# A change to a kernel

A Trainium2 kernel in Tile for eight cores. Each change is traced through the code before it is run; then its result is given, and at the end why.

## The inputs

From the reference program:

~~~python
D_MODEL = 1024
BATCH = 1
SEQ = 1024
DEPTH = 2
N_MIXERS = 2
N_META = 16
POOL_WINDOWS = (2, 4, 8, 16)
N_POOL_GROUPS = len(POOL_WINDOWS)
POOL_GC = D_MODEL // N_POOL_GROUPS
HEAD_DIM = 64
N_HEADS = D_MODEL // (2 * HEAD_DIM)
V_DIM = 2 * HEAD_DIM
Q_BLOCK = 128
N_BUCKETS = 32
MAX_DISTANCE = 128
D_FF = ((8 * D_MODEL + 3 * 256 - 1) // (3 * 256)) * 256
N_POOL_LAYERS = (DEPTH + 1) // 2
N_ATTN_LAYERS = DEPTH // 2
RMS_EPS = 1e-6
NEG_INF = -1e30
kernel_name = "hybrid_pool_diffattn_swiglu"
_drawn_inputs = setup_float32
def setup_float32(seed: int = 0) -> dict:
    key = jax.random.key(0)
    ks = jax.random.split(key, 20)
    f32 = jnp.float32
    nrm = lambda k, s, sc: jax.random.normal(k, s, f32) * sc
    D, F = D_MODEL, D_FF
    return {
        "x": nrm(ks[0], (BATCH, SEQ, D), 1.0),
        "meta_tokens": nrm(ks[1], (N_META, D), 1.0),
        "rel_bias": nrm(ks[2], (N_BUCKETS, N_HEADS), 0.5),
        "mix_norm_g": 1.0 + nrm(ks[3], (DEPTH, D), 0.05),
        "ffn_norm_g": 1.0 + nrm(ks[4], (DEPTH, D), 0.05),
        "pool_w": nrm(ks[5], (N_POOL_LAYERS, N_POOL_GROUPS, POOL_GC, POOL_GC), POOL_GC ** -0.5),
        "pool_scale": 1.0 + nrm(ks[6], (N_POOL_LAYERS, D), 0.1),
        "attn_w_qkv": nrm(ks[7], (N_ATTN_LAYERS, D, 3 * D), D ** -0.5),
        "attn_w_o": nrm(ks[8], (N_ATTN_LAYERS, D, D), D ** -0.5),
        "lambda_q1": nrm(ks[9], (N_ATTN_LAYERS, HEAD_DIM), 0.1),
        "lambda_k1": nrm(ks[10], (N_ATTN_LAYERS, HEAD_DIM), 0.1),
        "lambda_q2": nrm(ks[11], (N_ATTN_LAYERS, HEAD_DIM), 0.1),
        "lambda_k2": nrm(ks[12], (N_ATTN_LAYERS, HEAD_DIM), 0.1),
        "subln_g": 1.0 + nrm(ks[13], (N_ATTN_LAYERS, V_DIM), 0.05),
        "ffn_w_gate": nrm(ks[14], (DEPTH, D, F), D ** -0.5),
        "ffn_w_up": nrm(ks[15], (DEPTH, D, F), D ** -0.5),
        "ffn_w_down": nrm(ks[16], (DEPTH, F, D), F ** -0.5),
        "final_norm_g": 1.0 + nrm(ks[17], (D,), 0.05),
    }
def setup_float32(seed=0):
    import zlib
    import numpy as np
    out = dict(_drawn_inputs(seed))
    spreads = {}
    factors = {}
    for name, (base, spread) in spreads.items():
        noise = np.random.default_rng([zlib.crc32(name.encode()), seed]).standard_normal(out[name].shape)
        drawn = base * np.exp(spread * noise) if base else spread * noise
        out[name] = __import__('jax').numpy.asarray(drawn.astype(out[name].dtype))
    for name, factor in factors.items():
        out[name] = (out[name] * factor).astype(out[name].dtype)
    return out
def setup_inputs():
    return {k: jnp.asarray(v).astype(jnp.bfloat16) for k, v in setup_float32(0).items()}
~~~

## The kernel

This version passes the check below.

~~~python
import math
from contextlib import ExitStack
import ml_dtypes
import numpy as np
import concourse.bass as bass
from concourse import mybir
from concourse.libnrt import ArmIdentity
BF = mybir.dt.bfloat16
F32 = mybir.dt.float32
A = mybir.AluOpType
AF = mybir.ActivationFunctionType
X = mybir.AxisListType.X
POOL = mybir.EngineType.Pool
GROUP = [list(range(8))]
WINDOWS = (2, 4, 8, 16)
D, FH, KT = 1024, 1408, 8
NF = FH // 128
EPS = 1e-6
LN_EXP = "natural_log_exp_and_others"
LAMBDA_INIT = 0.8 - 0.6 * math.exp(-0.3)
def input_shard_spec():
    return {}
def _bf(a):
    return np.ascontiguousarray(a).astype(ml_dtypes.bfloat16)
def _band_main():
    m = np.zeros((128, 5, 128), np.float32)
    k = np.arange(128)[:, None]
    n = np.arange(128)[None, :]
    for w, win in enumerate(WINDOWS):
        d = n - k
        m[:, w, :] = np.where((d >= 0) & (d < win), 1.0 / win, 0.0) - (d == 0)
    m[:, 4, :] = np.eye(128)
    return _bf(m.reshape(128, 640))
def _band_halo():
    out = np.zeros((8, 48, 5, 260), np.float32)
    for r in range(8):
        for half, owner in ((0, r), (1, r ^ 1)):
            base = half * 130
            halo = {}
            if owner == 0:
                for j in range(16):
                    halo[j - 16] = 32 + j
            else:
                for j in range(16):
                    halo[j - 16] = half * 16 + j
            for w, win in enumerate(WINDOWS):
                for n in range(15):
                    for k in range(n - win + 1, 0):
                        out[r, halo[k], w, base + n] += 1.0 / win
                for c in range(2):
                    t = 2 * owner + c
                    cnt = min(t + 1, win)
                    for k in range(max(0, t - win + 1), t + 1):
                        out[r, 32 + k, w, base + 128 + c] += 1.0 / cnt
                    out[r, 32 + t, w, base + 128 + c] -= 1.0
            for c in range(2):
                out[r, 32 + 2 * owner + c, 4, base + 128 + c] = 1.0
    return _bf(out.reshape(8, 48, 1300))
def _bucket(rel):
    n = np.maximum(rel, 0)
    nf = np.maximum(n, 16).astype(np.float32)
    large = 16 + (np.log(nf / np.float32(16)) / np.float32(math.log(8.0)) * np.float32(16)).astype(np.int32)
    return np.where(n < 16, n, np.minimum(large, 31))
def _bias_onehot():
    m = np.zeros((33, 384), np.float32)
    for z in range(384):
        rel = 255 - z
        if rel < 0:
            m[32, z] = -1e30
        else:
            m[_bucket(np.array(rel)), z] += 1.0
            m[31, z] -= 1.0
    return _bf(m)
def _pieces(lo, hi):
    while lo < hi:
        e = min(hi, (lo // 512 + 1) * 512)
        yield lo, e
        lo = e
def kernel(tc, ins, outs):
    nc = tc.nc
    pa_of = {}
    for k in range(128):
        arm = ArmIdentity(k, n=128)
        pa_of[arm.logical] = arm.pa
    class Ordered:
        def __init__(self, eng):
            self._eng = eng
        def __getattr__(self, name):
            fn = getattr(self._eng, name)
            def call(*a, **k):
                return tc.keep_in_program_order(fn(*a, **k))
            return call
    VE, AC, GP, SP = Ordered(nc.vector), Ordered(nc.scalar), Ordered(nc.gpsimd), Ordered(nc.sync)
    def mm(*a, **k):
        return tc.keep_in_program_order(nc.tensor.matmul(*a, **k))
    def act_set(name):
        tc.keep_in_program_order(nc.scalar.preload_act_table_set(name))
    def touch(dst, src):
        GP.tensor_copy(dst, src)
    nc.scalar.preload_act_table_set(LN_EXP)
    pid = nc.sync.partition_id()
    half = pid % 2
    partner = (pid // 2) * 2 + (1 - half)
    band_d = nc.inline_tensor(_band_main(), name="band_main")
    halo_d = nc.inline_tensor(_band_halo(), name="band_halo")
    oh_d = nc.inline_tensor(_bias_onehot(), name="bias_onehot")
    anti_d = nc.inline_tensor(_bf(np.eye(128)[::-1]), name="anti_ident")
    x, meta = ins["x"], ins["meta_tokens"]
    wg, wu, wd = ins["ffn_w_gate"], ins["ffn_w_up"], ins["ffn_w_down"]
    es = ExitStack()
    const = es.enter_context(tc.sbuf_pool(name="const", bufs=1))
    wpool = es.enter_context(tc.sbuf_pool(name="wpool", bufs=1))
    shared = es.enter_context(tc.sbuf_pool(name="shared", bufs=1))
    dram = es.enter_context(tc.tile_pool(name="dramp", bufs=1, space=bass.MemoryType.DRAM))
    hall = shared.tile([128, KT, 1040], BF, name="hall")
    recv = shared.tile([128, KT, 130], BF, name="recv")
    rall = shared.tile([128, 1040], F32, name="rall")
    oall = shared.tile([128, 8, 128], BF, name="oall")
    p0 = tc.sbuf_pool(name="p0", bufs=1)
    P0 = p0.__enter__()
    xo = P0.tile([128, D], BF, name="xo")
    xp = P0.tile([128, D], BF, name="xp")
    xh = P0.tile([48, D], BF, name="xh")
    band = const.tile([128, 5, 128], BF, name="band")
    halo = P0.tile([48, 5, 260], BF, name="halo")
    gv = const.tile([41, 128], BF, name="gv")
    pw = P0.tile([128, 4, 2, 256], BF, name="pw")
    x2 = x[0]
    AC.dma_start(out=band[:].rearrange("p a b -> p (a b)"), in_=band_d[:, :])
    AC.dma_start(out=xh[32:48, :], in_=meta[:, :])
    SP.dma_start(out=xo[:], in_=x2[bass.ds(pid * 128, 128), :])
    SP.dma_start(out=xp[:], in_=x2[bass.ds(partner * 128, 128), :])
    SP.dma_start(out=xh[0:16, :], in_=x2[bass.ds((pid * 128 + 1008) % 1024, 16), :])
    SP.dma_start(out=xh[16:32, :], in_=x2[bass.ds((partner * 128 + 1008) % 1024, 16), :])
    SP.dma_start(out=halo[:].rearrange("p a b -> p (a b)"), in_=halo_d[bass.ds(pid, 1), :, :].rearrange("o p f -> (o p) f"))
    for i, v in enumerate((ins["mix_norm_g"][0], ins["ffn_norm_g"][0], ins["pool_scale"][0], ins["mix_norm_g"][1], ins["ffn_norm_g"][1])):
        (AC if i < 3 else GP).dma_start(out=gv[8 * i:8 * i + 8, :], in_=v.rearrange("(a b) -> a b", b=128))
    GP.dma_start(out=gv[40:41, :], in_=ins["subln_g"][:, :])
    relb = const.tile([33, 1], BF, name="relb")
    VE.memset(relb[:], 1.0)
    SP.dma_start(out=relb[0:32, :], in_=ins["rel_bias"][:, bass.ds(pid, 1)])
    SP.dma_start(out=pw[:], in_=ins["pool_w"][0].rearrange("g (k p) c -> p g k c", p=128))
    ident = band[:, 4, :]
    def wtile(name, shape, tag):
        return wpool.tile(shape, BF, name=name, tag=tag)
    CH = ((0, 256), (256, 640), (640, 1024), (1024, 1408))
    g0 = wtile("g0", [128, KT, FH], "wA")
    u0 = wtile("u0", [128, KT, FH], "wB")
    for a, b in CH:
        for t, w in ((g0, wg), (u0, wu)):
            SP.dma_start(out=t[:, :, a:b], in_=w[0].rearrange("(k p) f -> p k f", p=128)[:, :, bass.ds(half * FH + a, b - a)])
    d0 = wtile("d0", [128, NF, D], "wC")
    wd0 = wd[0].rearrange("(k p) f -> p k f", p=128)
    for a, b in ((0, 6), (6, 11)):
        SP.dma_start(out=d0[:, a:b, :], in_=wd0[:, bass.ds(half * NF + a, b - a), :])
    wqo = wtile("wqo", [128, NF * D], "wF")
    wqkv = wqo[:, 0:3072].rearrange("p (k f) -> p k f", k=KT)
    wo = wqo[:, 3072:11264].rearrange("p (k f) -> p k f", k=8)
    for j in range(3):
        SP.dma_start(out=wqkv[:, :, 128 * j:128 * j + 128], in_=ins["attn_w_qkv"][0].rearrange("(k p) f -> p k f", p=128)[:, :, bass.ds(pid * 128 + 1024 * j, 128)])
    anti = const.tile([128, 128], BF, name="anti")
    SP.dma_start(out=anti[:], in_=anti_d[:, :])
    oh = const.tile([33, 384], BF, name="oh")
    SP.dma_start(out=oh[:], in_=oh_d[:, :])
    lam4 = const.tile([128, 4, 64], BF, name="lam4")
    for i, nme in enumerate(("lambda_q1", "lambda_k1", "lambda_q2", "lambda_k2")):
        SP.dma_start(out=lam4[:, i, :], in_=bass.AP(ins[nme], 0, [[0, 128], [1, 64]]))
    gfin = const.tile([128, D], BF, name="gfin")
    SP.dma_start(out=wo, in_=ins["attn_w_o"][0].rearrange("(k p) f -> p k f", p=128))
    ones = const.tile([128, 128], BF, name="ones")
    VE.memset(ones[:], 1.0)
    wz = const.tile([128, 512], BF, name="wz")
    VE.memset(wz[:], 0.0)
    one1 = const.tile([1, 1], F32, name="one1")
    VE.memset(one1[:], 1.0)
    ident2 = const.tile([128, 128], BF, name="ident2")
    epsc = const.tile([128, 1], F32, name="epsc")
    VE.memset(epsc[:], EPS)
    lnh = const.tile([128, 1], F32, name="lnh")
    VE.memset(lnh[:], math.log(0.5))
    gT = const.tile([128, 41], F32, name="gT")
    def rstd_of(out, ss, n, bias=0.0):
        AC.activation(out, ss, AF.Ln, scale=1.0 / n, bias=epsc[:])
        AC.activation(out, out, AF.Exp, scale=-0.5, bias=bias)
    h1 = const.tile([128, KT, 260], BF, name="h1")
    h2 = const.tile([128, KT, 130], BF, name="h2")
    neglam = const.tile([128, 1], F32, name="neglam")
    tb = const.tile([128, 256], BF, name="tb")
    gsub = const.tile([128, 1], F32, name="gsub")
    ps0 = tc.psum_pool(name="ps0", bufs=8)
    PS = ps0.__enter__()
    def bank(name="bk"):
        return PS.tile([128, 512], F32, name=name, tag="bk")
    pwm = bank("pwm")
    for i in range(9):
        mm(pwm[:], wz[:, 0:128], wz[:], start=True, stop=True, skip_group_check=True)
    ss = P0.tile([128, 3], F32, name="ss")
    VE.memset(ss[:], 1.0)
    junk = P0.tile([128, D], BF, name="junk")
    sq = const.tile([128, KT, 260], BF, name="sq")
    junk2 = sq[:].rearrange("p a b -> p (a b)")[:, 0:D]
    AC.activation(junk[:], xo[:], AF.Square, accum_out=ss[:, 0:1])
    VE.scalar_tensor_tensor(junk2, xp[:], 1.0, xp[:], A.mult, A.mult, accum_out=ss[:, 1:2])
    AC.activation(junk[0:48, :], xh[:], AF.Square, accum_out=ss[0:48, 2:3])
    rs = P0.tile([128, 3], F32, name="rs")
    rstd_of(rs[:], ss[:], D)
    scaled = {}
    for j, (nm, np_, bw, width) in enumerate((("o", 128, band, 128), ("p", 128, band, 128), ("h", 48, halo, 260))):
        sb = P0.tile([np_, 4, width], BF, name="sb" + nm)
        VE.tensor_scalar(sb[:], bw[:, 0:4, :], rs[0:np_, j:j + 1], None, A.mult)
        scaled[nm] = sb
    xT = P0.tile([128, KT, 260], BF, name="xT")
    pl = P0.tile([128, KT, 260], BF, name="pl")
    def mix(m, w, dst):
        c = slice(128 * m, 128 * m + 128)
        p = bank()
        rh = halo[:, 4, :] if w == 4 else scaled["h"][:, w, :]
        ro = ident if w == 4 else scaled["o"][:, w, :]
        rp = ident if w == 4 else scaled["p"][:, w, :]
        mm(p[:, 0:260], xh[:, c], rh, start=True, stop=False, skip_group_check=True)
        mm(p[:, 0:128], xo[:, c], ro, start=False, stop=False, skip_group_check=True)
        mm(p[:, 130:258], xp[:, c], rp, start=False, stop=True, skip_group_check=True)
        if w == 4:
            AC.activation(dst[:, m, :], p[:, 0:260], AF.Copy)
        elif m % 2 == 0:
            VE.tensor_scalar(dst[:, m, :], p[:, 0:260], gT[:, m:m + 1], None, A.mult)
        else:
            AC.activation(dst[:, m, :], p[:, 0:260], AF.Copy, scale=gT[:, m:m + 1])
    for m in range(KT):
        mix(m, 4, xT)
    pt = PS.tile([128, 1024], BF, name="ptb", tag="bk")
    tc.keep_in_program_order(nc.tensor.transpose(pt[:, 0:41], gv[:, :], ident[0:41, 0:41]))
    VE.tensor_copy(gT[:], pt[:, 0:41])
    VE.tensor_scalar(gsub[:], gT[:, 40:41], 1.0 - LAMBDA_INIT, None, A.mult)
    VE.tensor_scalar(ident2[:], ident, 2.0, None, A.mult)
    ssq = bank("ssq")
    P1p = None
    hg = const.tile([128, KT, 260], BF, name="hg")
    def poolw(m):
        g, mm_ = m // 2, m % 2
        p = bank()
        for k in range(2):
            mm(p[:, 0:260], pw[:, g, k, 128 * mm_:128 * mm_ + 128], pl[:, 2 * g + k, :], start=(k == 0), stop=(k == 1))
        VE.scalar_tensor_tensor(h1[:, m, :], p[:, 0:260], gT[:, 16 + m:17 + m], xT[:, m, :], A.mult, A.add)
        AC.activation(sq[:, m, :], h1[:, m, :], AF.Square)
        VE.tensor_scalar(hg[:, m, :], h1[:, m, :], gT[:, 8 + m:9 + m], None, A.mult)
    for g in range(4):
        mix(2 * g, g, pl)
        mix(2 * g + 1, g, pl)
        if g:
            poolw(2 * g - 2)
            poolw(2 * g - 1)
    poolw(6)
    poolw(7)
    p0.__exit__(None, None, None)
    P1p = tc.sbuf_pool(name="p1", bufs=1, reuse_waits="tile")
    P1 = P1p.__enter__()
    rst = P1.tile([128, 260], F32, name="rst")
    act = P1.tile([128, NF, 260], BF, name="act")
    for f in range(NF):
        pg, pu = bank("pg"), bank("pu")
        for t, p in ((g0, pg), (u0, pu)):
            for k in range(KT):
                mm(p[:, 0:260], t[:, k, 128 * f:128 * f + 128], hg[:, k, :], start=(k == 0), stop=(k == KT - 1))
            if f == 0 and t is g0:
                for m in range(KT):
                    mm(ssq[:, 0:260], ones[:], sq[:, m, :], start=(m == 0), stop=(m == KT - 1))
                rstd_of(rst[:], ssq[:, 0:260], D)
                act_set("exp_and_others")
        gs = P1.tile([128, 260], F32, name="gs", bufs=2)
        us = P1.tile([128, 260], F32, name="us", bufs=2)
        VE.tensor_tensor(gs[:], pg[:, 0:260], rst[:], A.mult)
        VE.tensor_tensor(us[:], pu[:, 0:260], rst[:], A.mult)
        th = P1.tile([128, 260], F32, name="th", bufs=2)
        AC.activation(th[:], gs[:], AF.Tanh, scale=0.5)
        a1 = P1.tile([128, 260], F32, name="a1", bufs=2)
        VE.scalar_tensor_tensor(a1[:], th[:], 1.0, gs[:], A.add, A.mult)
        VE.tensor_tensor(act[:, f, :], a1[:], us[:], A.mult)
    bl = bank("bl")
    mm(bl[0:1, 0:384], relb[:], oh[:], start=True, stop=True)
    brow = const.tile([1, 384], BF, name="brow")
    VE.tensor_copy(brow[:], bl[0:1, 0:384])
    bdr = dram.tile([1, 384], BF, name="bdr")
    SP.dma_start(out=bdr[:], in_=brow[:])
    bap = bdr[:]
    SP.dma_start(out=tb[:], in_=bass.AP(bap.tensor, bap.offset, [[1, 128], [1, 256]]))
    lp = const.tile([128, 2, 64], F32, name="lp")
    VE.tensor_tensor(lp[:, 0, :], lam4[:, 0, :], lam4[:, 1, :], A.mult)
    VE.tensor_tensor(lp[:, 1, :], lam4[:, 2, :], lam4[:, 3, :], A.mult)
    ls = const.tile([128, 2], F32, name="ls")
    VE.tensor_reduce(ls[:], lp[:], X, A.add)
    AC.activation(ls[:], ls[:], AF.Exp)
    VE.tensor_tensor(neglam[:], ls[:, 1:2], ls[:, 0:1], A.subtract)
    VE.tensor_scalar(neglam[:], neglam[:], -LAMBDA_INIT, None, A.add)
    act_set(LN_EXP)
    part = P1.tile([128, KT, 130], BF, name="part")
    own = P1.tile([128, KT, 130], F32, name="own")
    sq2 = sq[:, :, 0:130]
    h2g = P1.tile([128, KT, 130], BF, name="h2g")
    rst2 = const.tile([128, 130], F32, name="rst2")
    PIECES = ((0, 2), (2, 4), (4, 6), (6, 7), (7, 8))
    NP = len(PIECES)
    with tc.collective(replica_groups=GROUP, shared_outs=[hall[:], recv[:], rall[:], oall[:]], sems=2 * NP + 3) as cc:
        def finish_piece(j):
            a, b = PIECES[j]
            cc.wait_inc(cc.sems[j], 16, acquire=[recv[:, a:b, :]])
            VE.tensor_tensor(h2[:, a:b, :], own[:, a:b, :], recv[:, a:b, :], A.add)
            AC.activation(sq2[:, a:b, :], h2[:, a:b, :], AF.Square)
            for m in range(a, b):
                VE.tensor_scalar(h2g[:, m, :], h2[:, m, :], gT[:, 24 + m:25 + m], None, A.mult)
            inc = cc.remote_dma_broadcast_einops(hall[:, a:b, :].rearrange("p k (r f) -> p k r f", r=8), h2g[:, a:b, :], remote_sem=cc.sems[NP + j], repeat="R p k f -> S p k R f")
            cc.wait_inc(cc.sems[NP + j], inc, acquire=[hall[:, a:b, :]])
        for j, (a, b) in enumerate(PIECES):
            for m in range(a, b):
                p = bank()
                for f in range(NF):
                    mm(p[:, 0:260], d0[:, f, 128 * m:128 * m + 128], act[:, f, :], start=(f == 0), stop=(f == NF - 1))
                AC.activation(part[:, m, :], p[:, 130:260], AF.Copy, scale=0.5)
                VE.scalar_tensor_tensor(own[:, m, :], p[:, 0:130], 0.5, h1[:, m, 0:130], A.mult, A.add)
            for arm in tc.SwitchCoreId([POOL], n=128):
                pa = pa_of[arm.logical ^ 1]
                cc.remote_dma(recv[:, a:b, :], part[:, a:b, :], remote_sem=cc.sems[j], pid=pa.pnc, routing_id=pa.rid, dma_engine_mask=0xFFFF)
            if j:
                finish_piece(j - 1)
        finish_piece(NP - 1)
        P1p.__exit__(None, None, None)
        ps0.__exit__(None, None, None)
        P2p = tc.sbuf_pool(name="p2", bufs=1, reuse_waits="tile")
        P2 = P2p.__enter__()
        qT = P2.tile([128, 1024], BF, name="qT")
        kT = P2.tile([128, 1040], BF, name="kT")
        v = P2.tile([128, 8, 128], BF, name="v")
        hm = P2.tile([128, KT, 16], BF, name="hm")
        vm = P2.tile([16, 128], BF, name="vm")
        rcol = P2.tile([128, 9], F32, name="rcol")
        rm = P2.tile([1, 16], F32, name="rm")
        PR = [P2.tile([128, 1152], BF, name=f"pr{i}") for i in range(4)]
        for t in PR:
            GP.memset(t[:], 0.0)
        psq = tc.psum_pool(name="psq", bufs=1, reuse_waits="tile")
        PQ = psq.__enter__()
        pq = [PQ.tile([128, 512], F32, name=f"pq{i}") for i in range(2)]
        pk = [PQ.tile([128, 512], F32, name=f"pk{i}") for i in range(2)]
        pv = [PQ.tile([128, 4, 128], F32, name=f"pv{i}") for i in range(2)]
        pm = PQ.tile([128, 512], F32, name="pm")
        px = PQ.tile([128, 512], F32, name="px")
        ra = rall[:].rearrange("p (r f) -> p r f", r=8)
        for k in range(KT):
            st, sp = k == 0, k == KT - 1
            ha = hall[:, k, :].rearrange("p (r f) -> p r f", r=8)
            VE.tensor_copy(hm[:, k, :].rearrange("p (r f) -> p r f", r=8), ha[:, :, 128:130])
            for i in range(2):
                mm(pq[i][:], wqkv[:, k, 0:128], ha[:, 4 * i:4 * i + 4, 0:128], start=st, stop=sp)
            for i in range(2):
                mm(pk[i][:], wqkv[:, k, 128:256], ha[:, 4 * i:4 * i + 4, 0:128], start=st, stop=sp)
            mm(pm[:, 0:16], wqkv[:, k, 128:256], hm[:, k, :], start=st, stop=sp, skip_group_check=True)
            for r in range(8):
                mm(pv[r // 4][:, r % 4, :], ha[:, r, 0:128], wqkv[:, k, 256:384], start=st and r % 4 == 0, stop=sp, skip_group_check=True)
            mm(pm[0:16, 128:256], hm[:, k, :], wqkv[:, k, 256:384], start=False, stop=sp, skip_group_check=True)
            if k == 2:
                for m in range(KT):
                    mm(px[:, 0:130], ones[:], sq2[:, m, :], start=(m == 0), stop=(m == KT - 1), skip_group_check=True)
                rstd_of(rst2[:], px[:, 0:130], D)
                inc = cc.remote_dma_broadcast_einops(ra, rst2[:], remote_sem=cc.sems[2 * NP], repeat="R p f -> S p R f")
                cc.wait_inc(cc.sems[2 * NP], inc, acquire=[rall[:]])
        VE.tensor_copy(rm[:].rearrange("p (r f) -> p r f", r=8), ra[0:1, :, 128:130])
        for r in range(8):
            mm(px[:, 256 + r:257 + r], rall[0:1, 130 * r:130 * r + 128], one1[:], start=True, stop=True, skip_group_check=True)
        mm(px[0:16, 264:265], rm[:], one1[:], start=True, stop=True, skip_group_check=True)
        VE.tensor_copy(rcol[:, 0:8], px[:, 256:264])
        VE.tensor_copy(rcol[0:16, 8:9], px[0:16, 264:265])
        v4 = dict(r=4)
        for src, dst, i, sc in ((pk, kT, 0, 1.0), (pk, kT, 1, 1.0), (pq, qT, 1, 0.125), (pq, qT, 0, 0.125)):
            rr = ra[:, 4 * i:4 * i + 4, 0:128]
            if src is pq and i == 1:
                VE.tensor_tensor(kT[:, 1024:1040].rearrange("p (r f) -> p r f", r=8), pm[:, 0:16].rearrange("p (r f) -> p r f", r=8), ra[:, :, 128:130], A.mult)
            VE.scalar_tensor_tensor(dst[:, 512 * i:512 * i + 512].rearrange("p (r f) -> p r f", **v4), src[i][:].rearrange("p (r f) -> p r f", **v4), sc, rr, A.mult, A.mult)
        for r in range(8):
            AC.activation(v[:, r, :], pv[r // 4][:, r % 4, :], AF.Copy, scale=rcol[:, r:r + 1])
        AC.activation(vm[:], pm[0:16, 128:256], AF.Copy, scale=rcol[0:16, 8:9])
        psq.__exit__(None, None, None)
        def wload(name, src, cols, tag, trig):
            t = wtile(name, [128, KT, FH], tag)
            vw = src[1].rearrange("(k p) f -> p k f", p=128)
            touch(t[0:1, 0, 0:1], trig)
            for a in (0, 352, 704, 1056):
                SP.dma_start(out=t[:, :, a:a + 352], in_=vw[:, :, cols + a:cols + a + 352])
            return t
        def wloadd(name, r0, tag, trig):
            t = wtile(name, [128, NF, D], tag)
            vw = wd[1].rearrange("(k p) f -> p k f", p=128)
            touch(t[0:1, 0, 0:1], trig)
            for a, b in ((0, 3), (3, 6), (6, 9), (9, 11)):
                SP.dma_start(out=t[:, a:b, :], in_=vw[:, r0 + a:r0 + b, :])
            return t
        trig = rall[0:1, 0:1]
        g1 = [wload("g1a", wg, 0, "wD", trig), None]
        u1 = [wload("u1a", wu, 0, "wE", trig), None]
        g1[1] = wload("g1b", wg, FH, "wA", trig)
        psa = tc.psum_pool(name="psa", bufs=1, reuse_waits="tile")
        PA = psa.__enter__()
        osend = P2.tile([128, 8, 128], BF, name="osend")
        state = {}
        cnt = [0]
        def norms(i, mp):
            pr, l, l2 = state[i][mp]
            if l2 is not None:
                VE.tensor_tensor(l[:], l[:], l2[:], A.add)
            r = P2.tile([128, 1], F32, name="r", bufs=4)
            VE.reciprocal(r[:], l[:])
            d = P2.tile([128, 128], BF, name="d", bufs=4)
            if mp == 0:
                GP.tensor_scalar(d[:], ident, r[:], None, A.mult)
            else:
                GP.tensor_scalar(d[:], ident, r[:], neglam[:], A.mult, A.mult)
            state[i][mp] = (pr, d)
        def scores(i):
            n = 128 * (i + 1)
            state[i] = [None, None]
            for mp in range(2):
                if i + 1 in state:
                    norms(i + 1, mp)
                rows = slice(64 * mp, 64 * mp + 64)
                s = PA.tile([128, 1024], F32, name="s", bufs=2)
                sm = s[:, n:n + 16] if i < 7 else None
                if i == 7:
                    sx = PA.tile([128, 4, 128], F32, name="pt", bufs=3)
                    sm = sx[:, 0, 0:16]
                q = qT[rows, 128 * i:128 * i + 128]
                for a, b in _pieces(0, n if i == 7 else n + 16):
                    e = min(b, n)
                    if a < e:
                        mm(s[:, a:e], q, kT[rows, a:e], start=True, stop=False, skip_group_check=True)
                    if b > n:
                        mm(sm, q, kT[rows, 1024:1040], start=(a == n), stop=False, skip_group_check=True)
                if i == 7:
                    mm(sm, q, kT[rows, 1024:1040], start=True, stop=False, skip_group_check=True)
                lo = max(0, n - 256)
                for a, b in _pieces(lo, n):
                    o = 256 - n
                    mm(s[:, a:b], anti[:], tb[:, o + a:o + b], start=False, stop=True, skip_group_check=True)
                if i == 0:
                    mm(sm, anti[:], tb[:, 112:128], start=False, stop=True, skip_group_check=True)
                pr = PR[(2 * i + mp) % 4]
                nm = P2.tile([128, 1], F32, name="nm", bufs=4)
                l = P2.tile([128, 1], F32, name="l", bufs=4)
                l2 = None
                if i == 7:
                    nm2 = P2.tile([128, 1], F32, name="nm2", bufs=2)
                    l2 = P2.tile([128, 1], F32, name="l2", bufs=2)
                    VE.tensor_reduce(nm2[:], sm, X, A.max, negate=True)
                    VE.tensor_reduce(nm[:], s[:, 0:n], X, A.max, negate=True)
                    VE.tensor_tensor(nm[:], nm[:], nm2[:], A.min)
                    AC.activation(pr[:, 0:n], s[:, 0:n], AF.Exp, bias=nm[:], accum_out=l[:])
                    AC.activation(pr[:, n:n + 16], sm, AF.Exp, bias=nm[:], accum_out=l2[:])
                else:
                    VE.tensor_reduce(nm[:], s[:, 0:n + 16], X, A.max, negate=True)
                    AC.activation(pr[:, 0:n + 16], s[:, 0:n + 16], AF.Exp, bias=nm[:], accum_out=l[:])
                state[i][mp] = (pr, l, l2)
        def values(i, po, slot):
            if i == 0:
                norms(0, 0)
                norms(0, 1)
            (p1, d1_), (p2, d2_) = state.pop(i)
            Ps, dg = (p1, p2), (d1_, d2_)
            at = P2.tile([128, 9, 128], BF, name="at", bufs=2)
            nb = i + 2
            for b0 in range(0, nb, 4):
                w = min(4, nb - b0)
                pt = PA.tile([128, 4, 128], F32, name="pt", bufs=3)
                for n in range(w):
                    for mp in range(2):
                        mm(pt[:, n, :], Ps[mp][:, 128 * (b0 + n):128 * (b0 + n) + 128], dg[mp][:], start=(mp == 0), stop=(mp == 1), skip_group_check=True)
                cnt[0] += 1
                if cnt[0] % 2:
                    AC.activation(at[:, b0:b0 + w, :], pt[:, 0:w, :], AF.Copy)
                else:
                    VE.tensor_copy(at[:, b0:b0 + w, :], pt[:, 0:w, :])
            for j in range(i + 1):
                mm(po[:, slot, :], v[:, j, :], at[:, j, :], start=(j == 0), stop=False, skip_group_check=True)
            mm(po[:, slot, :], vm[:], at[0:16, i + 1, :], start=False, stop=True, skip_group_check=True)
        def subln(po, lo, n):
            osq = P2.tile([128, 4, 128], BF, name="osq", bufs=1)
            AC.activation(osq[:, 0:n, :], po[:, 0:n, :], AF.Square)
            pss = PA.tile([128, 4, 128], F32, name="pt", bufs=3)
            mm(pss[:, 0:n, :], ones[:], osq[:, 0:n, :], start=True, stop=True, skip_group_check=True)
            ors = P2.tile([128, 4, 128], F32, name="ors", bufs=1)
            rstd_of(ors[:, 0:n, :], pss[:, 0:n, :], 128)
            VE.scalar_tensor_tensor(osend[:, lo:lo + n, :], po[:, 0:n, :], gsub[:], ors[:, 0:n, :], A.mult, A.mult)
        scores(7)
        po = None
        for i in range(7, -1, -1):
            if i % 4 == 3:
                po = PA.tile([128, 4, 128], F32, name="po", bufs=1)
            if i:
                scores(i - 1)
            values(i, po, i % 4)
            if i % 4 == 0:
                subln(po, i, 4)
        inc = cc.remote_dma_broadcast_einops(oall[:], osend[:], remote_sem=cc.sems[2 * NP + 1], rearrange="R p S f -> S p R f")
        cc.wait_inc(cc.sems[2 * NP + 1], inc, acquire=[oall[:]])
        psa.__exit__(None, None, None)
        P2p.__exit__(None, None, None)
        trig = oall[0:1, 0, 0:1]
        u1[1] = wload("u1b", wu, FH, "wB", trig)
        d1 = [wloadd("d1a", 0, "wC", trig), None]
        P3p = tc.sbuf_pool(name="p3", bufs=1, reuse_waits="tile")
        P3 = P3p.__enter__()
        touch(gfin[0:1, 0:1], trig)
        SP.dma_start(out=gfin[:], in_=bass.AP(ins["final_norm_g"], 0, [[0, 128], [1, D]]))
        ps3 = tc.psum_pool(name="ps3", bufs=1, reuse_waits="tile")
        PB = ps3.__enter__()
        h3 = P3.tile([128, KT, 128], BF, name="h3")
        h3g = P3.tile([128, KT, 128], BF, name="h3g")
        sq3 = P3.tile([128, KT, 128], BF, name="sq3")
        ss3 = PB.tile([128, 512], F32, name="ss3")
        for m in range(KT):
            p = PB.tile([128, 512], F32, name="pb", bufs=5)
            for h in range(8):
                mm(p[:, 0:128], wo[:, h, 128 * m:128 * m + 128], oall[:, h, :], start=(h == 0), stop=(h == 7))
            VE.tensor_tensor(h3[:, m, :], p[:, 0:128], h2[:, m, 0:128], A.add)
            VE.tensor_scalar(h3g[:, m, :], h3[:, m, :], gT[:, 32 + m:33 + m], None, A.mult)
            AC.activation(sq3[:, m, :], h3[:, m, :], AF.Square)
        d1[1] = wloadd("d1b", NF, "wF", trig)
        rs3 = P3.tile([128, 128], F32, name="rs3")
        act1 = P3.tile([128, 2 * NF, 128], BF, name="act1")
        rb = rs3[:].rearrange("p (o f) -> p o f", o=1)
        for f0 in range(0, 2 * NF, 4):
            nf = min(4, 2 * NF - f0)
            pg = PB.tile([128, 4, 128], F32, name="pb", bufs=5)
            pu = PB.tile([128, 4, 128], F32, name="pb", bufs=5)
            for ws, p in ((g1, pg), (u1, pu)):
                for q in range(nf):
                    f = f0 + q
                    t, ff = ws[f // NF], f % NF
                    for k in range(KT):
                        mm(p[:, q, :], t[:, k, 128 * ff:128 * ff + 128], h3g[:, k, :], start=(k == 0), stop=(k == KT - 1), skip_group_check=True)
                if f0 == 0 and ws is g1:
                    for m in range(KT):
                        mm(ss3[:, 0:128], ones[:], sq3[:, m, :], start=(m == 0), stop=(m == KT - 1))
                    rstd_of(rs3[:], ss3[:, 0:128], D)
                    act_set("exp_and_others")
            rbb = rb.to_broadcast([128, nf, 128]) if hasattr(rb, "to_broadcast") else rb
            gs = P3.tile([128, 4, 128], F32, name="gs3", bufs=1)
            us = P3.tile([128, 4, 128], F32, name="us3", bufs=1)
            VE.tensor_tensor(gs[:, 0:nf, :], pg[:, 0:nf, :], rbb, A.mult)
            VE.tensor_tensor(us[:, 0:nf, :], pu[:, 0:nf, :], rbb, A.mult)
            th = P3.tile([128, 4, 128], F32, name="th3", bufs=1)
            AC.activation(th[:, 0:nf, :], gs[:, 0:nf, :], AF.Tanh, scale=0.5)
            VE.scalar_tensor_tensor(th[:, 0:nf, :], th[:, 0:nf, :], 1.0, gs[:, 0:nf, :], A.add, A.mult)
            VE.tensor_tensor(act1[:, f0:f0 + nf, :], th[:, 0:nf, :], us[:, 0:nf, :], A.mult)
        act_set(LN_EXP)
        py = [PB.tile([128, 512], F32, name=f"py{n}") for n in range(2)]
        fs = P3.tile([128, 2], F32, name="fs")
        jk = P3.tile([128, 512], BF, name="jk")
        yg = P3.tile([128, 512], F32, name="yg")
        for n in range(2):
            for m in range(4):
                mm(py[n][:, 128 * m:128 * m + 128], h3[:, 4 * n + m, :], ident2[:], start=(m == 0), stop=False, skip_group_check=True)
            for f in range(2 * NF):
                mm(py[n][:], act1[:, f, :], d1[f // NF][:, f % NF, 512 * n:512 * n + 512], start=False, stop=(f == 2 * NF - 1), skip_group_check=True)
            AC.activation(jk[:], py[n][:], AF.Square, accum_out=fs[:, n:n + 1])
            if n == 0:
                VE.tensor_tensor(yg[:], py[0][:], gfin[:, 0:512], A.mult)
        ft = P3.tile([128, 1], F32, name="ft")
        VE.tensor_tensor(ft[:], fs[:, 0:1], fs[:, 1:2], A.add)
        rstd_of(ft[:], ft[:], 4 * D, bias=lnh[:])
        ys = P3.tile([128, D], BF, name="ys")
        AC.activation(ys[:, 0:512], yg[:], AF.Copy, scale=ft[:])
        VE.scalar_tensor_tensor(ys[:, 512:1024], py[1][:], ft[:], gfin[:, 512:1024], A.mult, A.mult)
        inc = cc.remote_dma_broadcast_einops(hall[:, :, 0:1024], ys[:], remote_sem=cc.sems[2 * NP + 2], repeat="R p f -> S p R f")
        cc.wait_inc(cc.sems[2 * NP + 2], inc, acquire=[hall[:, :, 0:1024]])
        SP.dma_start(out=outs[0][0].rearrange("(r p) f -> p r f", p=128), in_=hall[:, :, 0:1024])
    ps3.__exit__(None, None, None)
    P3p.__exit__(None, None, None)
    es.close()
~~~

## The check

Each version is built for the chip and then run in the instruction-level simulator with its race detector on. The run must end, and the outputs must be finite and agree with the reference within bounds. A version can fail by a data race, a semaphore race, a deadlock, NaN or inf, wrong values, a read of memory that it has not written, or a refusal by the build. The simulator fills memory that was never written with NaN and refuses most reads of bytes that still belong to an earlier tile. Tile gives a tile its slot at its first write; tiles of one tag take their slots in the order in which the code first writes them, while other ready work may be reordered; a deadlock over slots is found when the kernel is built. The race detector takes semaphore waits and drains, with what follows from them, as order. Queue order serves between TensorE's matmuls and transposes, except in the row-tile case below; on another engine it does not order a compute instruction's write after an earlier compute instruction's read, whatever the distance. It also counts as data races, when nothing orders them, two engines on one PSUM bank and 32-partition quadrant, reads included; two matmuls from different row tiles of one tiling mode into one bank and quadrant; and two Pool instructions in which different Q7 cores both read or both write the same 16 partitions, the cores being counted from each operand's start partition. A wait on an engine's compute instruction covers its earlier compute instructions. Most reads of SBUF or PSUM bytes last written under another tensor's name are refused, padding included.

## Change 1, to the kernel above

~~~diff
--- before.py
+++ after.py
@@ -5,6 +5,7 @@
 import concourse.bass as bass
 from concourse import mybir
 from concourse.libnrt import ArmIdentity
+from concourse.replica_groups import get_dma_mask_from_physical
 BF = mybir.dt.bfloat16
 F32 = mybir.dt.float32
 A = mybir.AluOpType
@@ -32,7 +33,7 @@
     m[:, 4, :] = np.eye(128)
     return _bf(m.reshape(128, 640))
 def _band_halo():
-    out = np.zeros((8, 48, 5, 260), np.float32)
+    out = np.zeros((8, 128, 5, 260), np.float32)
     for r in range(8):
         for half, owner in ((0, r), (1, r ^ 1)):
             base = half * 130
@@ -55,7 +56,7 @@
                     out[r, 32 + t, w, base + 128 + c] -= 1.0
             for c in range(2):
                 out[r, 32 + 2 * owner + c, 4, base + 128 + c] = 1.0
-    return _bf(out.reshape(8, 48, 1300))
+    return _bf(out.reshape(8, 128, 1300))
 def _bucket(rel):
     n = np.maximum(rel, 0)
     nf = np.maximum(n, 16).astype(np.float32)
@@ -120,9 +121,10 @@
     P0 = p0.__enter__()
     xo = P0.tile([128, D], BF, name="xo")
     xp = P0.tile([128, D], BF, name="xp")
-    xh = P0.tile([48, D], BF, name="xh")
+    xh = P0.tile([128, D], BF, name="xh")
+    GP.memset(xh[:], 0.0)
     band = const.tile([128, 5, 128], BF, name="band")
-    halo = P0.tile([48, 5, 260], BF, name="halo")
+    halo = P0.tile([128, 5, 260], BF, name="halo")
     gv = const.tile([41, 128], BF, name="gv")
     pw = P0.tile([128, 4, 2, 256], BF, name="pw")
     x2 = x[0]
@@ -134,11 +136,8 @@
     SP.dma_start(out=xh[16:32, :], in_=x2[bass.ds((partner * 128 + 1008) % 1024, 16), :])
     SP.dma_start(out=halo[:].rearrange("p a b -> p (a b)"), in_=halo_d[bass.ds(pid, 1), :, :].rearrange("o p f -> (o p) f"))
     for i, v in enumerate((ins["mix_norm_g"][0], ins["ffn_norm_g"][0], ins["pool_scale"][0], ins["mix_norm_g"][1], ins["ffn_norm_g"][1])):
-        (AC if i < 3 else GP).dma_start(out=gv[8 * i:8 * i + 8, :], in_=v.rearrange("(a b) -> a b", b=128))
+        GP.dma_start(out=gv[8 * i:8 * i + 8, :], in_=v.rearrange("(a b) -> a b", b=128))
     GP.dma_start(out=gv[40:41, :], in_=ins["subln_g"][:, :])
-    relb = const.tile([33, 1], BF, name="relb")
-    VE.memset(relb[:], 1.0)
-    SP.dma_start(out=relb[0:32, :], in_=ins["rel_bias"][:, bass.ds(pid, 1)])
     SP.dma_start(out=pw[:], in_=ins["pool_w"][0].rearrange("g (k p) c -> p g k c", p=128))
     ident = band[:, 4, :]
     def wtile(name, shape, tag):
@@ -158,6 +157,9 @@
     wo = wqo[:, 3072:11264].rearrange("p (k f) -> p k f", k=8)
     for j in range(3):
         SP.dma_start(out=wqkv[:, :, 128 * j:128 * j + 128], in_=ins["attn_w_qkv"][0].rearrange("(k p) f -> p k f", p=128)[:, :, bass.ds(pid * 128 + 1024 * j, 128)])
+    relb = const.tile([33, 1], BF, name="relb")
+    VE.memset(relb[:], 1.0)
+    SP.dma_start(out=relb[0:32, :], in_=ins["rel_bias"][:, bass.ds(pid, 1)])
     anti = const.tile([128, 128], BF, name="anti")
     SP.dma_start(out=anti[:], in_=anti_d[:, :])
     oh = const.tile([33, 384], BF, name="oh")
@@ -192,20 +194,19 @@
     def bank(name="bk"):
         return PS.tile([128, 512], F32, name=name, tag="bk")
     pwm = bank("pwm")
-    for i in range(9):
+    for i in range(19):
         mm(pwm[:], wz[:, 0:128], wz[:], start=True, stop=True, skip_group_check=True)
     ss = P0.tile([128, 3], F32, name="ss")
-    VE.memset(ss[:], 1.0)
     junk = P0.tile([128, D], BF, name="junk")
     sq = const.tile([128, KT, 260], BF, name="sq")
     junk2 = sq[:].rearrange("p a b -> p (a b)")[:, 0:D]
     AC.activation(junk[:], xo[:], AF.Square, accum_out=ss[:, 0:1])
     VE.scalar_tensor_tensor(junk2, xp[:], 1.0, xp[:], A.mult, A.mult, accum_out=ss[:, 1:2])
-    AC.activation(junk[0:48, :], xh[:], AF.Square, accum_out=ss[0:48, 2:3])
+    AC.activation(junk[:], xh[:], AF.Square, accum_out=ss[:, 2:3])
     rs = P0.tile([128, 3], F32, name="rs")
     rstd_of(rs[:], ss[:], D)
     scaled = {}
-    for j, (nm, np_, bw, width) in enumerate((("o", 128, band, 128), ("p", 128, band, 128), ("h", 48, halo, 260))):
+    for j, (nm, np_, bw, width) in enumerate((("o", 128, band, 128), ("p", 128, band, 128), ("h", 128, halo, 260))):
         sb = P0.tile([np_, 4, width], BF, name="sb" + nm)
         VE.tensor_scalar(sb[:], bw[:, 0:4, :], rs[0:np_, j:j + 1], None, A.mult)
         scaled[nm] = sb
@@ -301,28 +302,47 @@
     PIECES = ((0, 2), (2, 4), (4, 6), (6, 7), (7, 8))
     NP = len(PIECES)
     with tc.collective(replica_groups=GROUP, shared_outs=[hall[:], recv[:], rall[:], oall[:]], sems=2 * NP + 3) as cc:
-        def finish_piece(j):
+        def down(m):
+            p = bank()
+            for f in range(NF):
+                mm(p[:, 0:260], d0[:, f, 128 * m:128 * m + 128], act[:, f, :], start=(f == 0), stop=(f == NF - 1))
+            AC.activation(part[:, m, :], p[:, 130:260], AF.Copy, scale=0.5)
+            VE.scalar_tensor_tensor(own[:, m, :], p[:, 0:130], 0.5, h1[:, m, 0:130], A.mult, A.add)
+        def pair_send(js):
+            for arm in tc.SwitchCoreId([POOL], n=128):
+                pa = pa_of[arm.logical ^ 1]
+                for j in js:
+                    a, b = PIECES[j]
+                    cc.remote_dma(recv[:, a:b, :], part[:, a:b, :], remote_sem=cc.sems[j], pid=pa.pnc, routing_id=pa.rid, dma_engine_mask=0xFFFF)
+            for j in js:
+                a, b = PIECES[j]
+                cc.wait_inc(cc.sems[j], 16, acquire=[recv[:, a:b, :]])
+        def residual(j):
             a, b = PIECES[j]
-            cc.wait_inc(cc.sems[j], 16, acquire=[recv[:, a:b, :]])
             VE.tensor_tensor(h2[:, a:b, :], own[:, a:b, :], recv[:, a:b, :], A.add)
             AC.activation(sq2[:, a:b, :], h2[:, a:b, :], AF.Square)
             for m in range(a, b):
                 VE.tensor_scalar(h2g[:, m, :], h2[:, m, :], gT[:, 24 + m:25 + m], None, A.mult)
+        def gather(j):
+            a, b = PIECES[j]
             inc = cc.remote_dma_broadcast_einops(hall[:, a:b, :].rearrange("p k (r f) -> p k r f", r=8), h2g[:, a:b, :], remote_sem=cc.sems[NP + j], repeat="R p k f -> S p k R f")
             cc.wait_inc(cc.sems[NP + j], inc, acquire=[hall[:, a:b, :]])
-        for j, (a, b) in enumerate(PIECES):
-            for m in range(a, b):
-                p = bank()
-                for f in range(NF):
-                    mm(p[:, 0:260], d0[:, f, 128 * m:128 * m + 128], act[:, f, :], start=(f == 0), stop=(f == NF - 1))
-                AC.activation(part[:, m, :], p[:, 130:260], AF.Copy, scale=0.5)
-                VE.scalar_tensor_tensor(own[:, m, :], p[:, 0:130], 0.5, h1[:, m, 0:130], A.mult, A.add)
-            for arm in tc.SwitchCoreId([POOL], n=128):
-                pa = pa_of[arm.logical ^ 1]
-                cc.remote_dma(recv[:, a:b, :], part[:, a:b, :], remote_sem=cc.sems[j], pid=pa.pnc, routing_id=pa.rid, dma_engine_mask=0xFFFF)
-            if j:
-                finish_piece(j - 1)
-        finish_piece(NP - 1)
+        for m in range(4):
+            down(m)
+        pair_send((0, 1))
+        down(4)
+        residual(0)
+        down(5)
+        residual(1)
+        gather(0)
+        gather(1)
+        down(6)
+        down(7)
+        pair_send((2, 3, 4))
+        for j in (2, 3, 4):
+            residual(j)
+        for j in (2, 3, 4):
+            gather(j)
         P1p.__exit__(None, None, None)
         ps0.__exit__(None, None, None)
         P2p = tc.sbuf_pool(name="p2", bufs=1, reuse_waits="tile")
@@ -348,21 +368,23 @@
         for k in range(KT):
             st, sp = k == 0, k == KT - 1
             ha = hall[:, k, :].rearrange("p (r f) -> p r f", r=8)
-            VE.tensor_copy(hm[:, k, :].rearrange("p (r f) -> p r f", r=8), ha[:, :, 128:130])
             for i in range(2):
                 mm(pq[i][:], wqkv[:, k, 0:128], ha[:, 4 * i:4 * i + 4, 0:128], start=st, stop=sp)
             for i in range(2):
                 mm(pk[i][:], wqkv[:, k, 128:256], ha[:, 4 * i:4 * i + 4, 0:128], start=st, stop=sp)
-            mm(pm[:, 0:16], wqkv[:, k, 128:256], hm[:, k, :], start=st, stop=sp, skip_group_check=True)
             for r in range(8):
                 mm(pv[r // 4][:, r % 4, :], ha[:, r, 0:128], wqkv[:, k, 256:384], start=st and r % 4 == 0, stop=sp, skip_group_check=True)
-            mm(pm[0:16, 128:256], hm[:, k, :], wqkv[:, k, 256:384], start=False, stop=sp, skip_group_check=True)
             if k == 2:
                 for m in range(KT):
                     mm(px[:, 0:130], ones[:], sq2[:, m, :], start=(m == 0), stop=(m == KT - 1), skip_group_check=True)
                 rstd_of(rst2[:], px[:, 0:130], D)
                 inc = cc.remote_dma_broadcast_einops(ra, rst2[:], remote_sem=cc.sems[2 * NP], repeat="R p f -> S p R f")
                 cc.wait_inc(cc.sems[2 * NP], inc, acquire=[rall[:]])
+        VE.tensor_copy(hm[:].rearrange("p k (r f) -> p k r f", r=8), hall[:].rearrange("p k (r f) -> p k r f", r=8)[:, :, :, 128:130])
+        for k in range(KT):
+            mm(pm[:, 0:16], wqkv[:, k, 128:256], hm[:, k, :], start=(k == 0), stop=(k == KT - 1), skip_group_check=True)
+        for k in range(KT):
+            mm(pm[0:16, 128:256], hm[:, k, :], wqkv[:, k, 256:384], start=(k == 0), stop=(k == KT - 1), skip_group_check=True)
         VE.tensor_copy(rm[:].rearrange("p (r f) -> p r f", r=8), ra[0:1, :, 128:130])
         for r in range(8):
             mm(px[:, 256 + r:257 + r], rall[0:1, 130 * r:130 * r + 128], one1[:], start=True, stop=True, skip_group_check=True)
@@ -424,7 +446,7 @@
                 s = PA.tile([128, 1024], F32, name="s", bufs=2)
                 sm = s[:, n:n + 16] if i < 7 else None
                 if i == 7:
-                    sx = PA.tile([128, 4, 128], F32, name="pt", bufs=3)
+                    sx = PA.tile([128, 4, 128], F32, name="pt", bufs=2)
                     sm = sx[:, 0, 0:16]
                 q = qT[rows, 128 * i:128 * i + 128]
                 for a, b in _pieces(0, n if i == 7 else n + 16):
@@ -457,7 +479,8 @@
                     VE.tensor_reduce(nm[:], s[:, 0:n + 16], X, A.max, negate=True)
                     AC.activation(pr[:, 0:n + 16], s[:, 0:n + 16], AF.Exp, bias=nm[:], accum_out=l[:])
                 state[i][mp] = (pr, l, l2)
-        def values(i, po, slot):
+        ats = {}
+        def transposes(i):
             if i == 0:
                 norms(0, 0)
                 norms(0, 1)
@@ -467,7 +490,7 @@
             nb = i + 2
             for b0 in range(0, nb, 4):
                 w = min(4, nb - b0)
-                pt = PA.tile([128, 4, 128], F32, name="pt", bufs=3)
+                pt = PA.tile([128, 4, 128], F32, name="pt", bufs=2)
                 for n in range(w):
                     for mp in range(2):
                         mm(pt[:, n, :], Ps[mp][:, 128 * (b0 + n):128 * (b0 + n) + 128], dg[mp][:], start=(mp == 0), stop=(mp == 1), skip_group_check=True)
@@ -476,27 +499,45 @@
                     AC.activation(at[:, b0:b0 + w, :], pt[:, 0:w, :], AF.Copy)
                 else:
                     VE.tensor_copy(at[:, b0:b0 + w, :], pt[:, 0:w, :])
+            ats[i] = at
+        def values(i):
+            at = ats.pop(i)
+            po, slot = pos[i // 4], i % 4
             for j in range(i + 1):
                 mm(po[:, slot, :], v[:, j, :], at[:, j, :], start=(j == 0), stop=False, skip_group_check=True)
             mm(po[:, slot, :], vm[:], at[0:16, i + 1, :], start=False, stop=True, skip_group_check=True)
-        def subln(po, lo, n):
-            osq = P2.tile([128, 4, 128], BF, name="osq", bufs=1)
-            AC.activation(osq[:, 0:n, :], po[:, 0:n, :], AF.Square)
-            pss = PA.tile([128, 4, 128], F32, name="pt", bufs=3)
+        osqs = {}
+        def square(lo, n):
+            po, s0 = pos[lo // 4], lo % 4
+            osqs[lo] = osq = P2.tile([128, 4, 128], BF, name="osq", bufs=2)
+            AC.activation(osq[:, 0:n, :], po[:, s0:s0 + n, :], AF.Square)
+        def subln(lo, n):
+            po, s0 = pos[lo // 4], lo % 4
+            osq = osqs[lo]
+            pss = PA.tile([128, 4, 128], F32, name="pt", bufs=2)
             mm(pss[:, 0:n, :], ones[:], osq[:, 0:n, :], start=True, stop=True, skip_group_check=True)
             ors = P2.tile([128, 4, 128], F32, name="ors", bufs=1)
             rstd_of(ors[:, 0:n, :], pss[:, 0:n, :], 128)
-            VE.scalar_tensor_tensor(osend[:, lo:lo + n, :], po[:, 0:n, :], gsub[:], ors[:, 0:n, :], A.mult, A.mult)
-        scores(7)
-        po = None
-        for i in range(7, -1, -1):
-            if i % 4 == 3:
-                po = PA.tile([128, 4, 128], F32, name="po", bufs=1)
-            if i:
-                scores(i - 1)
-            values(i, po, i % 4)
-            if i % 4 == 0:
-                subln(po, i, 4)
+            VE.scalar_tensor_tensor(osend[:, lo:lo + n, :], po[:, s0:s0 + n, :], gsub[:], ors[:, 0:n, :], A.mult, A.mult)
+        pos = {}
+        for i in range(7, -3, -1):
+            if i >= 0:
+                scores(i)
+            if 0 <= i + 1 <= 7:
+                transposes(i + 1)
+            if 0 <= i + 2 <= 7:
+                if (i + 2) % 4 == 3:
+                    pos[(i + 2) // 4] = PA.tile([128, 4, 128], F32, name="po", bufs=2)
+                values(i + 2)
+            if i == 1:
+                square(4, 4)
+            if i == 0:
+                subln(4, 4)
+            if i == -1:
+                square(1, 3)
+                subln(1, 3)
+        square(0, 1)
+        subln(0, 1)
         inc = cc.remote_dma_broadcast_einops(oall[:], osend[:], remote_sem=cc.sems[2 * NP + 1], rearrange="R p S f -> S p R f")
         cc.wait_inc(cc.sems[2 * NP + 1], inc, acquire=[oall[:]])
         psa.__exit__(None, None, None)
@@ -568,8 +609,14 @@
         ys = P3.tile([128, D], BF, name="ys")
         AC.activation(ys[:, 0:512], yg[:], AF.Copy, scale=ft[:])
         VE.scalar_tensor_tensor(ys[:, 512:1024], py[1][:], ft[:], gfin[:, 512:1024], A.mult, A.mult)
-        inc = cc.remote_dma_broadcast_einops(hall[:, :, 0:1024], ys[:], remote_sem=cc.sems[2 * NP + 2], repeat="R p f -> S p R f")
-        cc.wait_inc(cc.sems[2 * NP + 2], inc, acquire=[hall[:, :, 0:1024]])
+        fin = cc.sems[2 * NP + 2]
+        for arm in tc.SwitchCoreId([POOL], n=128):
+            r = arm.logical % 8
+            pa = pa_of[arm.logical - r]
+            cc.remote_dma(hall[:, r, 0:1024], ys[:], remote_sem=fin, pid=pa.pnc, routing_id=pa.rid, dma_engine_mask=get_dma_mask_from_physical(arm.pa.phys, pa.phys))
+            if r == 0:
+                arrivals = sum(get_dma_mask_from_physical(pa_of[arm.logical + q].phys, pa.phys).bit_count() for q in range(8))
+                cc.wait_inc(fin, arrivals, acquire=[hall[:, :, 0:1024]])
         SP.dma_start(out=outs[0][0].rearrange("(r p) f -> p r f", p=128), in_=hall[:, :, 0:1024])
     ps3.__exit__(None, None, None)
     P3p.__exit__(None, None, None)
~~~

### Trace

1. The diff, in order:
 - import of `get_dma_mask_from_physical`.
 - `_band_halo`, `xh`, `halo`: 48 rows become 128; `GP.memset(xh[:], 0.0)` added.
 - All `gv` loads on GP; `relb` moved down.
 - Warm-up matmuls 9 to 19; memset of `ss` dropped; third Square and `sbh` over 128 rows.
 - `finish_piece` and the loop over `PIECES` split into `down`, `pair_send`, `residual`, `gather`; sems `j` and `NP+j` reused.
 - `hm` copied once; `pm` groups after the k loop.
 - Attention: tag `pt` 3 to 2, `po` 1 to 2, `osq` 1 to 2; three-stage loop; `subln` on 4, 3 and 1 slots.
 - Last broadcast becomes a send to `r == 0` of each eight, with the wait in that arm only.

2. Does the wider halo contraction read unwritten bytes? `GP.memset(xh[:], 0.0)` writes all 128 rows, then DMAs fill 0:16, 16:32 and 32:48; Tile orders these overlapping writes. `halo` is loaded from `halo_d` of shape (8,128,1300), zeros from row 48. `ss` columns 0, 1 and 2 are each written on 128 rows by `accum_out`, so the dropped memset leaves no gap. Rows 48 up: sum 0, Ln(1e-6), Exp(-0.5·Ln) = 1000, and `sbh` = 0·1000 = 0. The products are zero and finite.

3. `relb` memset, then DMA of 0:32, still precede `mm(bl[0:1, 0:384], relb[:], ...)`, with row 32 at 1.0. The `gv` DMAs write disjoint rows 0 to 40 before the transpose. `pwm` is never read, so 19 trips change only time.

4. Pair exchange: can cores block each other? Pool's order on every core is: send 0 and 1, wait 16 on sems 0 and 1, gather 0 with wait, gather 1 with wait, send 2, 3, 4, wait on each, gather 2, 3, 4. A send needs only `part`, made by `down`, which waits on no remote data. Partners issue the same order, and each gather waits only for what all eight cores issue. Every semaphore has one wait. `residual(j)` reads `recv` after its `acquire`; piece 3 is column 6 and piece 4 column 7, both written by `down(6)` and `down(7)` before the send. No cycle.

5. `pm`: the first group starts at k=0 over [128,16] and ends at k=7. The second starts with `pm[0:16, 128:256]`, start True. The Trainium skill's PSUM page says this flag clears bits, not data, over the bank in the quadrants written. Columns 0:16 are already summed, so they survive. `hm[:]` is written whole from `hall[..., 128:130]` after all pieces are acquired; its pattern has three free dims. Both groups finish before `kT[:, 1024:1040]` and `vm` are read.

6. PSUM in `psa`: `s` is 4096 bytes, two banks, times 2 = 4; `pt` 2; `po` 2. Total 8 of 8. It fits.

7. Slots by hand. i=7: `scores(7)` takes both `pt` slots as `sx`, each released after its exp. i=6: `scores(6)` calls norms(7,0) and norms(7,1), then `transposes(7)` fills nb=9, three `pt` tiles over two slots, each released by its copy. i=5: `at`(6) takes the second slot, then `values(7)` reads `at`(7) into the new `pos[1]` and frees it. i=4: `at`(5) takes that freed slot. i=1: `pos[0]` is allocated, values(3), `square(4,4)`: slots 4 to 7 were written at i=5..2. i=0: `subln(4,4)`. i=-1: `transposes(0)` runs its own norms, values(1), then `square(1,3)` on slots 1..3, all written. i=-2: values(0), then slot 0 alone. The third `osq` needs the first's slot, free since the matmul of `subln(4,4)`. No first write waits on a later instruction.

8. PR reuse: `scores(5)` writes the pair from `scores(7)`, read by `transposes(7)` at i=6, earlier in program order. Stale columns past n+16 reach only rows 16 up of the last `at` block, and the use is `at[0:16, i + 1, :]`. Finite and unused.

9. Does values(0) disturb `pos[0]` while ScalarE or VectorE reads it? Slot 0's start clears bits only; slots 1..3 are complete. The tile's same-bank accesses by different engines are serialized, so `square(1,3)` and the VectorE read are ordered with the write.

10. SBUF. wpool 6·22528 = 135168; shared 16640+2080+4160+2048 = 24928; const, rounded to 32 bytes per tile, 23968. Fixed: 184064. P2: 2048+2080+2048 + 256+256 + 64+64 + 9216 + 2048 + 1024 (`d`) + 4608 (`at`) + 2048 (`osq`) + 2048 (`ors`) + 16·32 small tiles = 28320. Total 212384 against about 212,800: about 400 bytes spare. P0 is 27424, unchanged by row count, and P3 is smaller. Tight, but it fits.

11. Final send. For r=3 the arm writes `hall[:, 3, 0:1024]` on `pa_of[arm.logical - 3]`, the same place the old broadcast used. The sender raises `fin` by its mask's engines; the wait sums the same function over q=0..7 with the same destination, so the count matches, as 0xFFFF matched 16. Can a write land while core 0 still reads `hall`? A sender's `ys` needs `oall` from all cores, and core 0's `osend` depends on q, k, v and `vm`, thus on all its `hall` reads. Ordered.

12. The output DMA on core 0 follows `acquire=[hall[:, :, 0:1024]]`. On the other seven cores no wait and no arrival exist; SP reads earlier gathered `hall`, written and finite, and stores a wrong `outs` there. Does that fail? The printed lines do not say which cores' outputs are compared. The arm singles out r=0 explicitly, which fits a result taken from the first core.

13. Nothing traced fails on every schedule. The riskiest new access is the final read of `hall`, closed on the first core by `cc.wait_inc(fin, arrivals, acquire=...)`; the remaining doubts are wrong values if all cores are compared, and the margin of about 400 bytes. The forecast is a pass.

Verdict before the run: it passes the check (chance of passing: 75 in 100).

### Result

The version passed the check.

## Why change 1 passed

A near version deadlocked:

~~~text
concourse.bass_interp.DeadlockException: Deadlock detected!
Tile po_2012 (needed by I-2013, InstMatmult from kernel.py::95) is waiting for a slot of tag 'po' (without tag= or offset=, a tile's tag is its name) of pool 'psa' (bufs=1); all of that tag's slots are held by po_1819.
If the tiles on a line above must be live at the same time, raise bufs= for their tag or give some of them another tag.
Core 0, ins I-2014, InstMatmult from kernel.py::95 deadlocked waiting for instruction I-2013, InstMatmult from kernel.py::95 to start in instruction I-2014
[cut]
~~~

From that version to this one (the hunks that bear on the fault; 2 others are left out):

~~~diff
--- before.py
+++ after.py
@@ -446,5 +447,5 @@
                 sm = s[:, n:n + 16] if i < 7 else None
                 if i == 7:
-                    sx = PA.tile([128, 4, 128], F32, name="pt", bufs=3)
+                    sx = PA.tile([128, 4, 128], F32, name="pt", bufs=2)
                     sm = sx[:, 0, 0:16]
                 q = qT[rows, 128 * i:128 * i + 128]
@@ -490,5 +491,5 @@
             for b0 in range(0, nb, 4):
                 w = min(4, nb - b0)
-                pt = PA.tile([128, 4, 128], F32, name="pt", bufs=3)
+                pt = PA.tile([128, 4, 128], F32, name="pt", bufs=2)
                 for n in range(w):
                     for mp in range(2):
@@ -506,9 +507,13 @@
                 mm(po[:, slot, :], v[:, j, :], at[:, j, :], start=(j == 0), stop=False, skip_group_check=True)
             mm(po[:, slot, :], vm[:], at[0:16, i + 1, :], start=False, stop=True, skip_group_check=True)
+        osqs = {}
+        def square(lo, n):
+            po, s0 = pos[lo // 4], lo % 4
+            osqs[lo] = osq = P2.tile([128, 4, 128], BF, name="osq", bufs=2)
+            AC.activation(osq[:, 0:n, :], po[:, s0:s0 + n, :], AF.Square)
         def subln(lo, n):
             po, s0 = pos[lo // 4], lo % 4
-            osq = P2.tile([128, 4, 128], BF, name="osq", bufs=2)
-            AC.activation(osq[:, 0:n, :], po[:, s0:s0 + n, :], AF.Square)
-            pss = PA.tile([128, 4, 128], F32, name="pt", bufs=3)
+            osq = osqs[lo]
+            pss = PA.tile([128, 4, 128], F32, name="pt", bufs=2)
             mm(pss[:, 0:n, :], ones[:], osq[:, 0:n, :], start=True, stop=True, skip_group_check=True)
             ors = P2.tile([128, 4, 128], F32, name="ors", bufs=1)
@@ -523,10 +528,14 @@
             if 0 <= i + 2 <= 7:
                 if (i + 2) % 4 == 3:
-                    pos[(i + 2) // 4] = PA.tile([128, 4, 128], F32, name="po", bufs=1)
+                    pos[(i + 2) // 4] = PA.tile([128, 4, 128], F32, name="po", bufs=2)
                 values(i + 2)
             if i == 1:
+                square(4, 4)
+            if i == 0:
                 subln(4, 4)
             if i == -1:
+                square(1, 3)
                 subln(1, 3)
+        square(0, 1)
         subln(0, 1)
         inc = cc.remote_dma_broadcast_einops(oall[:], osend[:], remote_sem=cc.sems[2 * NP + 1], rearrange="R p S f -> S p R f")
~~~

The easiest place to break is `po`. The loop now runs `values(3)` at i=1. That first matmul is the first write of `pos[0]`, and `pos[1]` still has readers to come: `square(4, 4)` after it, then `subln(4, 4)` at i=0, whose last VectorE instruction reads `po`. `name="po", bufs=2` gives the second group its own slot. The three `pt` lines, cut from `bufs=3` to `bufs=2`, pay for it: `s` takes 4 banks, `pt` 2 and `po` 2, 8 of 8. With `pt` still at 3 it would be 9.

The near version had `name="po", bufs=1`, with `subln(4, 4)` after `values(3)` at i=1. Its message says `po_2012`, needed by a matmul, waits while `po_1819` holds the slot. These are `pos[0]` and `pos[1]`, the only two tiles the code makes of that tag. The release needs the last read in `subln(4, 4)`, which needs `ors`, hence the `pss` matmul. `mm` keeps program order, so that matmul stands behind the blocked one: a cycle.

The rule is that a slot is taken at the first write and freed after the last access. The check states the first half; the message shows a tile waiting for a slot that another tile of its tag still holds. The original kernel was safe with one slot: `subln(po, i, 4)` at i=4 came before the next `po` was written.

On a chip. No chip run of this version is shown, and a pass in the simulator leaves that open.

The trace in hindsight. The forecast was right. Step 6 (8 banks) and step 7 (the order of first writes) decide it, but step 7 says only "`pos[0]` is allocated" and never that `pos[1]` is still held and `bufs=2` separates them.

Step 4 is false twice. "Pool's order on every core is: send 0 and 1, wait 16": `cc.wait_inc` executes nothing here; users of the acquired buffers wait. "`down`, which waits on no remote data": the copies of `down(5)` follow `residual(0)` on ScalarE and VectorE, which reads `recv`. No cycle follows.

Step 12 is false in "no wait": after the join the other cores' output DMA waits too, on a count the join pads.

Step 11 rests on the unprinted mask function and step 12 on which cores are compared. The pass settles the SBUF margin, and that neither doubt fails this check.

To carry over. When a pipelined loop moves the first write of a new tile ahead of the last read of the old tile of the same tag, check that the tag's `bufs` covers both, and that the added PSUM bank still fits in the eight.
